# A change to a kernel

A Trainium2 kernel in raw Bass. Each change is traced through the code before it is run; then its result is given, and at the end why.

## The inputs

From the reference program:

~~~python
D_MODEL = 1024
BATCH = 1
SEQ = 512
DEPTH = 2
DEC_BATCH = 8
DEC_SEQ = 16
PAST_LEN = 128
CHUNK = 64
EPS = 1e-6
BRANCHES = 4
A_HEADS = 8
A_KV_HEADS = 2
A_GROUP = A_HEADS // A_KV_HEADS
A_HEAD_DIM = 64
WINDOW = 128
A_WIN_CHUNKS = WINDOW // CHUNK
A_SCALE = A_HEAD_DIM ** -0.5
N_BUCKETS = 32
MAX_DISTANCE = 128
POOL_WINDOWS = (2, 4, 8, 16)
POOL_GROUPS = 4
POOL_GROUP_DIM = 128
POOL_WIDTH = POOL_GROUPS * POOL_GROUP_DIM
POOL_HIST = max(POOL_WINDOWS) - 1
C_HEADS = 8
C_Q_RANK = 256
C_KV_RANK = 128
C_NOPE_DIM = 64
C_ROPE_DIM = 32
C_V_DIM = 64
C_SCALE = (C_NOPE_DIM + C_ROPE_DIM) ** -0.5
ROPE_BASE = 10000.0
Q_BLOCK = 128
CONV_WIDTH = 512
CONV_K = 31
D_FF = -(-8 * D_MODEL // (3 * 256)) * 256
IN_SIZES = (A_HEADS * A_HEAD_DIM, A_KV_HEADS * A_HEAD_DIM, A_KV_HEADS * A_HEAD_DIM, POOL_WIDTH,
            C_Q_RANK, C_KV_RANK, C_ROPE_DIM, 2 * CONV_WIDTH, BRANCHES * D_MODEL)
IN_COLS = sum(IN_SIZES)
kernel_name = 'hybrid_streaming_encoder_step'
~~~

The reference program's inputs, by name, type and shape:

~~~text
x_prompt: float32 [1, 512, 1024]
x_sample: float32 [8, 16, 1024]
cache_mla_ckv: float32 [2, 8, 128, 128]
cache_mla_kpe: float32 [2, 8, 128, 32]
cache_swa_k: float32 [2, 8, 128, 2, 64]
cache_swa_v: float32 [2, 8, 128, 2, 64]
state_pool: float32 [2, 8, 15, 512]
state_conv: float32 [2, 8, 30, 512]
norm_mix: float32 [2, 1024]
norm_ffn: float32 [2, 1024]
norm_final: float32 [1024]
w_in: float32 [2, 1024, 6816]
swa_sinks: float32 [2, 8]
rel_bias: float32 [32, 8]
w_o_a: float32 [2, 512, 1024]
w_pool: float32 [2, 4, 128, 128]
pool_scale: float32 [2, 512]
w_o_b: float32 [2, 512, 1024]
c_q_norm: float32 [2, 256]
w_uq: float32 [2, 256, 768]
c_kv_norm: float32 [2, 128]
w_uk: float32 [2, 128, 512]
w_uv: float32 [2, 128, 512]
w_o_c: float32 [2, 512, 1024]
conv_w: float32 [2, 31, 512]
conv_b: float32 [2, 512]
conv_ln_g: float32 [2, 512]
conv_ln_b: float32 [2, 512]
w_o_d: float32 [2, 512, 1024]
w_out: float32 [2, 1024, 1024]
w_ff_gate: float32 [2, 1024, 2816]
w_ff_up: float32 [2, 1024, 2816]
w_ff_down: float32 [2, 2816, 1024]
~~~

## The kernel

This version passes the check below. Parts that the changes do not touch are left out, as marked.

~~~python
import math
from contextlib import ExitStack
import concourse.bass as bass
import numpy as np
from concourse import mybir
F32 = mybir.dt.float32
F32R = mybir.dt.float32r
ACT = mybir.ActivationFunctionType
ALU = mybir.AluOpType
AX = mybir.AxisListType
P = 128
L = 2
# ... lines 13 to 122 left out
        add(a, 0, HW, F_SUM2)
        add(b, 0, HW)
        add(a, 1, HW, F_SUM1)
        loads.append((UW, first, sums))
        add(b, 0, HW, F_SUM4)
        add(b, 1, HW)
        loads.append((UW, plain, sums))
    t = 0
    for c, n in enumerate(FF_CHUNKS):
        for pair in range(n // 2):
            if c == 0 and pair == 0:
                for _ in range(4):
                    unit(KT)
            else:
                quad()
                quad()
        for _ in range(KT):
            unit(n)
    return ops, loads, quads, units, plain, sums
FF_OPS, FF_LOADS, FF_QUADS, FF_UNITS, N_PLAIN, N_SUMS = _ff_operands()
N_QUADS, N_FF_UNITS = len(FF_QUADS), len(FF_UNITS)
FF_STREAM = len(FF_LOADS) - KT
USES = FF_G0 + N_FF_UNITS // 2
class Signal:
    def __init__(self, sem, per_layer, credit=0):
        self.sem, self.per, self.credit = sem, per_layer, credit
    def at(self, layer, k):
        return layer * self.per + (k + self.credit)
def encoder(nc, io):
    ctx = ExitStack()
    with ctx:
        base = -(-nc.sbuf_base // 64) * 64
        def sb(name, shape, dt, offset):
            size = -(-int(np.prod(shape[1:])) * 4 // 32) * 32
            assert base + offset + size <= nc.sbuf_usable_end, (name, offset + size)
            return nc.alloc_sbuf_tensor_at(name, shape, dt, offset=base + offset), offset + size
        at = 0
        h_hi, at = sb("h_hi", [P, KT, T], F32R, at)
        h_lo, at = sb("h_lo", [P, KT, T], F32R, at)
        w_raw, w_hi, w_lo = [None] * 2, [None] * 2, [None] * 2
        raw, t_sum = [None] * 4, [None] * 4
        for s in range(2):
            w_raw[s], at = sb(f"w_raw{s}", [P, UW], F32, at)
            raw[s] = w_raw[s]
        for s in range(2):
            w_hi[s], at = sb(f"w_hi{s}", [P, UW], F32R, at)
            w_lo[s], at = sb(f"w_lo{s}", [P, UW], F32R, at)
            if s == 0:
                raw[2], _ = sb("w_raw2", [P, UW], F32, at - 2 * UW * 4)
                raw[3], _ = sb("w_raw3", [P, UW], F32, at - UW * 4)
            else:
                t_sum[F_SUM3], _ = sb("w_sum3", [P, HW], F32, at - 2 * UW * 4)
                t_sum[F_SUM2], _ = sb("w_sum2", [P, HW], F32, at - 2 * UW * 4 + HW * 4)
                t_sum[F_SUM4], _ = sb("w_sum4", [P, HW], F32, at - UW * 4)
        x, at = sb("x", [P, KT, T], F32, at)
        ident, at = sb("ident", [P, P], F32, at)
        ones, at = sb("ones", [P, P], F32, at)
        dup, at = sb("dup", [64, P], F32, at)
        cs, at = sb("cos_sin", [P, T], F32, at)
        bias_p_at = at
        bias_p, at = sb("bias_prompt", [P, 4, P], F32, at)
        bias_s, at = sb("bias_sample", [P, SKEYS], F32, at)
        vec, at = sb("vec", [P, NVEC], F32, at)
# ... lines 186 to 191 stand in the diff
        t2 = [t2a, t2b]
        sq_at = at
        sq0, at = sb("square0", [P, T], F32, at)
        sq1, at = sb("square1", [P, T], F32, at)
        sq = [sq0, sq1]
        rstd, at = sb("rstd", [P, T], F32, at)
        ff_at = at
        wuq, at = sb("w_uq", [P, 2, NH * P], F32, at)
        wuk, at = sb("w_uk", [P, NH, P], F32, at)
        wuv, at = sb("w_uv", [P, NH * 64], F32, at)
        wpl_at = at
        wpl, at = sb("w_pool", [P, 4, P], F32, at)
        kTs_at = at
        kTs, at = sb("k_sample", [P, NB, SKEYS], F32, at)
        Vs_at = at
        Vs, at = sb("v_sample", [SKEYS, NB, P], F32, at)
        ccT, at = sb("ckv_cache_t", [P, NB, PAST], F32, at)
        cct, at = sb("ckv_cache_tok", [P, NB, P], F32, at)
        kpc, at = sb("kpe_cache", [P, NB, PAST], F32, at)
        ntk, at = sb("ckv_new_tok", [P, NB, P], F32, at)
        R = at
        o = R
        y, o = sb("conv_out", [P, 4, T], F32, o)
        cvp, oe = sb("conv_prompt", [P, 4, CH + NP], F32, o)
        cvs, oe = sb("conv_sample", [P, 4, NB, CH + NQ], F32, oe)
        pool_at = oe
        pbp, oe = sb("pool_prompt", [P, 4, PH + NP], F32, oe)
        pbs, q_at = sb("pool_sample", [P, 4, NB, PH + NQ], F32, oe)
        qT, o = sb("q_window", [P, 4 * T], F32, q_at)
        kT, o = sb("k_window", [P, 2, NP], F32, o)
        v_at = o
        vT, o = sb("v_window", [P, T], F32, o)
        ckvT, o = sb("ckv", [P, T], F32, o)
        kper_at = o
        kper, o = sb("kpe_raw", [64, T], F32, o)
        cq_at = o
        cq, o = sb("cq", [P, 2, T], F32, o)
        v_tok = [sb("v_tok_0", [P, NH * 64], F32, bias_p_at)[0], sb("v_tok_1", [P, NH * 64], F32, Vs_at)[0],
                 sb("v_tok_2", [P, NH * 64], F32, Vs_at + NP * 4)[0], sb("v_tok_3", [P, NH * 64], F32, kTs_at)[0]]
        o_lo, o = sb("o_lo", [P, 4, T], F32R, R)
        o_hi, o = sb("o_hi", [P, 4, T], F32R, o)
        kpeT, o = sb("kpe", [P, T], F32, o)
        small, o = sb("softmax_stats", [P, 64], F32, o)
        assert o <= pool_at
        vwin = [sb("v_tok0", [P, 4, P], F32, kper_at)[0], sb("v_tok1", [P, 4, P], F32, wpl_at)[0]]
        oc, _ = sb("o_window_sample", [P, 512], F32, v_at)
        kh, qh = [None] * 2, [None] * 2
        kh[0], o = sb("k_head0", [P, NP], F32, q_at)
        kh[1], o = sb("k_head1", [P, NP], F32, o)
        qh[0], o = sb("q_head0", [P, NP], F32, o)
        qh[1], o = sb("q_head1", [P, NP], F32, o)
        qls, o = sb("q_latent_sample", [P, NB, NH, NQ], F32, o)
        qps, o = sb("q_sample", [P, NB, NH, NQ], F32, o)
        assert o <= v_at + T * 4
        cout, o = sb("o_latent_heads", [P, 4, T], F32, pool_at)
        wukt, o = sb("w_uk_t", [P, NH * 64], F32, o)
        assert o <= q_at
        oTs, _ = sb("o_latent_sample", [P, NH, NS], F32, cq_at)
        pws = t2b
        pw0s = pws[:, 0:NB * (PH + NQ)].rearrange("p (b t) -> p b t", b=NB)
        pw1s = pws[:, NB * (PH + NQ):2 * NB * (PH + NQ)].rearrange("p (b t) -> p b t", b=NB)
        S, PT = [sq0, sq1], [t2b, rstd]
        macc = x
# ... lines 255 to 268 left out
        ah, al, af = [None] * 7, [None] * 7, [None] * 7
        for n in range(4, 7):
            ah[n], o = sb(f"act_hi{n}", [P, 4, HALF], F32R, o)
            af[n], _ = sb(f"act{n}", [P, 4, HALF], F32, o)
# ... lines 273 to 275 left out
        for n in range(4):
            ah[n], _ = sb(f"act_hi{n}", [P, 4, HALF], F32R, n * 4 * HALF * 4)
            af[n], _ = sb(f"act{n}", [P, 4, HALF], F32, (4 + n) * 4 * HALF * 4)
            al[n], _ = sb(f"act_lo{n}", [P, 4, HALF], F32R, (4 + n) * 4 * HALF * 4)
        late, _ = sb("act_late", [P, 4, HALF], F32, sq_at)
        A11, S3, S2, A12, S1, A22, S4 = range(7)
# ... lines 282 to 491 left out
        def _(eng):
            eng.sem_inc(w_split.sem, w_split.credit)
            eng.sem_inc(lo_plain.sem, lo_plain.credit)
            for l in range(L):
                def split(pair, s, width):
                    eng.wait_ge(w_loaded[s].sem, w_loaded[s].at(l, pair * 16 + 16))
                    for part, cols in enumerate(parts(width)):
# ... lines 499 to 503 left out
                        eng.tensor_tensor(w_lo[s][:, cols], w_raw[s][:, cols],
                                          w_hi[s][:, cols].bitcast(F32), ALU.subtract).then_inc(w_split.sem, 1)
# ... lines 506 to 512 left out
                for n, op in enumerate(FF_OPS):
                    if op.summed is None:
                        src, hi, lo = ff_operand(n)
                        eng.wait_ge(op_high.sem, op_high.at(l, n + 1))
                        eng.tensor_tensor(lo, src, hi.bitcast(F32), ALU.subtract).then_inc(lo_plain.sem, 1)
        @block.tensor
        def _(eng):
# ... lines 520 to 553 left out
            for l in range(L):
# ... lines 555 to 908 left out
                def quad(q, units):
                    n, pair, up = FF_QUADS[q], q // 2, q % 2
                    def act(i):
                        if q == 0:
                            eng.wait_ge(n_split.sem, n_split.at(l, i + 1))
                        return i
                    if units:
                        psum(0, FF_G0 + units // 2)
                    elif up:
                        eng.wait_ge(gate_act.sem, gate_act.at(l, 4 * pair + 1))
                    else:
                        eng.wait_ge(up_first.sem, up_first.at(l, pair))
                    block_product(n, QX, act(A11), True)
                    if units:
                        psum(1, FF_G0 + units // 2)
                    else:
                        eng.wait_ge(p_sum.sem, p_sum.at(l, 2 * q - 1))
                    block_product(n + 1, QW, act(S3), True)
                    eng.wait_ge(p_copy.sem, p_copy.at(l, 5 * q + 1))
                    block_product(n + 2, QY, act(S2), False)
                    block_product(n + 3, QX, act(A12), False)
                    eng.wait_ge(p_copy.sem, p_copy.at(l, 5 * q + 3))
                    block_product(n + 4, QV, act(S1), False)
                    block_product(n + 5, QZ, act(A22), False)
                    eng.wait_ge(p_copy.sem, p_copy.at(l, 5 * q + 5))
                    block_product(n + 6, QV, act(S4), False)
                def hu_tile(k):
                    return hu_hi[:, k, :], hu_lo[:, k, :]
                ff_unit(0, hu_tile, h_tile(2 * KT))
                layer_norm_sum(l, 1)
                eng.matmul(QZ, hu_hi[:, 0, 0:P], hu_hi[:, 0, 0:HALF], start=True, stop=True)
                for u in range(1, 4):
                    ff_unit(u, hu_tile)
                u = 4
                for c, size in enumerate(FF_CHUNKS):
                    for pair in ff_pairs(c):
                        q = 2 * pair - 2
                        quad(q, u if pair == ff_pairs(c)[0] else 0)
                        quad(q + 1, 0)
                    first, pair = sum(FF_CHUNKS[0:c]), ff_pairs(c)[-1]
                    for m in range(KT):
                        if m == 0:
                            eng.wait_ge(up_first.sem, up_first.at(l, pair))
                            eng.wait_ge(ff_value.sem, ff_value.at(l, 2 * pair + 2))
                        if m == 1:
                            eng.wait_ge(p_copy.sem, p_copy.at(l, 5 * (2 * pair - 1) + 4))
                            eng.wait_ge(p_sum.sem, p_sum.at(l, 2 * (2 * pair - 1) + 1))
                        ff_unit(u, f_slot, (lambda k: eng.wait_ge(ff_ready.sem, ff_ready.at(l, first + k + 1)))
                                if m == 0 else None)
                        u += 1
            layer_norm_sum(L, 0)
        def filled(eng, l, name):
            eng.wait_ge(side.sem, side.at(l, BANK[name][0]))
            return B[BANK[name][1]]
        def freed(name):
            return b_free[BANK[name][1]].sem
        @block.scalar
        def _(eng):
            for b in range(4, 8):
                eng.sem_inc(b_free[b].sem, 1)
            eng.sem_inc(outs.sem, 1)
            eng.wait_ge(eps_set, 1)
            def square_x(l, a, k):
# ... lines 972 to 977 stand in the diff
                    eng.activation(rstd[:, cols], bank[:, 0:HALF], ACT.Sqrt, bias=eps[:, :], scale=1.0 / width)\
                       .then_inc(freed(name(hf)), 1)
            def h_high(l, a, k):
                eng.wait_ge(t_ready.sem, t_ready.at(l, KT * a + k + 1))
                dst = hu_hi if a else h_hi
                eng.activation(dst[:, k, :], t2[k % 2][:, :], ACT.Copy).then_inc(hi_ready.sem, 1)
            def x_ready(l):
                for s in range(2):
                    eng.wait_ge(g_free[s].sem, g_free[s].at(l, 0))
# ... lines 987 to 992 stand in the diff
                              relv[:, :].unsqueeze(1).to_broadcast([NH, 16, RELW])).then_inc(rel_parked, 16)
            for l in range(L):
                x_ready(l)
                eng.wait_ge(t_ready.sem, t_ready.at(l, 0))
                stds(l, lambda hf: ("norm", 0, hf), DM)
                eng.wait_ge(outs.sem, outs.at(l, 0))
                eng.dma_start(cvs[:, :, :, :].rearrange("p g b t -> p (g b) t"), layer_of(io["conv_hist"], l))\
                   .then_inc(hist_loaded.sem, 16)
                eng.dma_start(pbs[:, :, :, :].rearrange("p g b t -> p (g b) t"), layer_of(io["pool_hist"], l))\
                   .then_inc(hist_loaded.sem, 16)
                for k in range(KT):
                    h_high(l, 0, k)
                eng.wait_ge(rel_parked, 16 * 4)
                scr = io["rel_scr"].tensor
                row, plane = RELW - 1, CHUNK * RELW
                for hh in range(2):
                    eng.dma_start(bias_p[64 * hh:64 * hh + 64, :, :],
                                  bass.AP(scr, hh * plane + 63, [[row, 64], [2 * plane, 4], [1, P]]))\
                       .then_inc(bias_loaded.sem, 16)
                for h in range(NH):
                    eng.dma_start(bias_s[NQ * h:NQ * h + NQ, :],
                                  bass.AP(scr, h * plane + 63, [[row, NQ], [1, SKEYS]])).then_inc(bias_loaded.sem, 16)
                def take(u):
                    eng.wait_ge(unit_done.sem, unit_done.at(l, u + 1))
                    return G[u % 2], g_free[u % 2].sem
                for i in range(4):
                    g, free = take(2 * i)
                    eng.wait_ge(g_free[1].sem, g_free[1].at(l, 2 * i))
                    for hf, cols in halves:
                        eng.activation(sg[:, cols], g[:, hf, 0:HALF], ACT.Sigmoid).then_inc(free, 1)
                eng.wait_ge(hist_loaded.sem, hist_loaded.at(l, 32))
                for i in range(4):
                    g, free = take(8 + i)
                    eng.activation(pbp[:, i, PH:PH + HALF], g[:, 0, 0:HALF], ACT.Copy).then_inc(free, 1)
                    eng.activation(pbp[:, i, PH + HALF:PH + NP], g[:, 1, 0:PT1], ACT.Copy)
                    eng.activation(pbs[:, i, :, PH:PH + NQ], heads(g[:, 1, PT1:HALF]), ACT.Copy).then_inc(free, 1)
                read_unit(eng, l, 7)
                out = lambda name: layer_of(io[name], l)
                eng.dma_start(out("o_conv_p"), cvp[:, :, NP:NP + CH]).then_inc(hist_out.sem, 16)
                eng.dma_start(out("o_conv_s"), cvs[:, :, :, :].rearrange("p g b t -> p (g b) t"))\
                   .then_inc(hist_out.sem, 16)
                read_unit(eng, l, 10)
                read_unit(eng, l, 11)
                eng.dma_start(out("o_pool_p"), pbp[:, :, NP:NP + PH]).then_inc(hist_out.sem, 16)
                eng.dma_start(out("o_pool_s"), pbs[:, :, :, :].rearrange("p g b t -> p (g b) t"))\
                   .then_inc(hist_out.sem, 16)
                def copy_unit(u, dst, rows=P):
                    g, free = take(u)
                    for hf, cols in halves:
                        eng.activation(dst[0:rows, cols], g[0:rows, hf, 0:HALF], ACT.Copy).then_inc(free, 1)
                eng.dma_start(io["x_park"], x[:, :, :]).then_inc(x_parked.sem, 16)
                copy_unit(12, ckvT)
                copy_unit(13, kper, 64)
                copy_unit(14, cq[:, 0, :])
                copy_unit(15, cq[:, 1, :])
                g, free = take(16)
                for kv, part in enumerate((slice(0, 64), slice(64, 128))):
                    ins = eng.activation(kT[part, kv, 0:HALF], g[part, 0, 0:HALF], ACT.Copy)
                    eng.activation(kT[part, kv, HALF:NP], g[part, 1, 0:PT1], ACT.Copy)
                ins.then_inc(free, 1)
                eng.activation(kTs[:, :, 64:SKEYS], heads(g[:, 1, PT1:HALF]), ACT.Copy).then_inc(free, 1)
                copy_unit(17, vT)
                def queries_out(t):
# ... lines 1056 to 1201 left out
                    if h + 1 < NH:
                        keys(h + 1)
                    merge_gate(2 * KT + h)
                    turn(2)
                    if h + 1 < NH:
                        sample_queries(h + 1)
                    turn(3)
                    part = slice(64 * (h % 2), 64 * (h % 2) + 64)
                    bank = filled(eng, l, ("Cv", h))
                    eng.activation(cout[part, h // 2, 0:NP], bank[part, :], ACT.Copy).then_inc(freed(("Cv", h)), 1)
                def s_out(b):
                    bank = filled(eng, l, ("Sv", b))
                    eng.activation(oTs[:, :, NQ * b:NQ * b + NQ], heads(bank[:, 0:P]), ACT.Copy)\
                       .then_inc(freed(("Sv", b)), 1)
                c_exp(4 * NH, ("Ss", 0), SK)
                for b in range(NB):
                    if b + 1 < NB:
                        c_exp(4 * NH + b + 1, ("Ss", b + 1), SK)
                    bank = filled(eng, l, ("St", b))
                    eng.activation(PT[b % 2][:, 0:2 * P], bank[:, 0:2 * P], ACT.Copy).then_inc(freed(("St", b)), 1)
                    if b:
                        s_out(b - 1)
                s_out(NB - 1)
                bank = filled(eng, l, "Su")
                eng.activation(cout[:, :, NP:T], bank[:, :].rearrange("p (t q) -> p t q", t=4), ACT.Copy)\
                   .then_inc(freed("Su"), 1)
                evacuated(eng, l, ("Cv", NH - 2))
                evacuated(eng, l, ("Cv", NH - 1))
                evacuated(eng, l, "Su")
                branch_high(BRANCH_C, lambda t: cout[:, t, 0:NP], lambda t: cout[:, t, NP:T])
                eng.wait_ge(outs.sem, outs.at(l, 16 * 4))
                for s in range(2):
                    with eng.Fori(4 * s, 4 * s + 4) as m:
                        merge_gate(m + 3 * KT)
                        eng.wait_ge(merged.sem, merged.at(l, m + (3 * KT + 1)))
                        eng.activation(m_hi[:, bass.ds(m, 1), :], macc[:, bass.ds(m, 1), :], ACT.Copy)\
                           .then_inc(hi_ready.sem, 1)
                    tiles = slice(4 * s, 4 * s + 4)
                    eng.wait_ge(h_ready.sem, h_ready.at(l, KT + 4 * s + 4))
                    eng.wait_ge(x_parked.sem, x_parked.at(l, 16))
                    eng.dma_start(x[:, tiles, :], io["x_park"][:, tiles, :]).then_inc(x_back[s].sem, 16)
                def x_added(k, p0):
                    eng.wait_ge(g_free[k % 2].sem, g_free[k % 2].at(l, 2 * (p0 + k // 2) + 2))
                def cast(n):
                    op = FF_OPS[n]
                    if n >= RING:
                        eng.wait_ge(op_done.sem, op_done.at(l, n - RING + 1))
                    if op.summed is None:
                        eng.wait_ge(ff_loaded[op.load % 4].sem, ff_loaded[op.load % 4].at(l, 16 * (op.load // 4 + 1)))
                    else:
                        q = max(k for k in range(N_QUADS) if FF_QUADS[k] <= n)
                        eng.wait_ge(t_made.sem, t_made.at(l, 4 * q + op.summed + 1))
                    src, hi, _ = ff_operand(n)
                    eng.activation(hi, src, ACT.Copy).then_inc(op_high.sem, 1)
                for k in range(KT):
                    x_added(k, A_UNITS // 2 + M_PAIRS)
                    square_x(l, 0, k)
                    h_high(l, 1, k)
                    if k == 5:
                        cast(0)
                        cast(1)
                    elif k == 6:
                        cast(2)
# ... lines 1265 to 1270 stand in the diff
                def silu(t):
                    eng.wait_ge(g_free[0].sem, g_free[0].at(l, 2 * (FF_G0 + t) + 2))
                    eng.activation(sg[:, :], sg[:, :], ACT.Silu).then_inc(ff_scaled.sem, 1)
                def f_high(t, src, slot):
                    eng.wait_ge(ff_value.sem, ff_value.at(l, t + 1))
                    eng.activation(f_slot(slot)[0], src, ACT.Copy).then_inc(ff_high.sem, 1)
                def act_high(n, made):
                    eng.wait_ge(n_step.sem, n_step.at(l, made))
                    eng.activation(ah[n][:, :, :], af[n][:, :, :], ACT.Copy).then_inc(n_high.sem, 1)
                cast(6)
                cast(7)
                silu(0)
                cast(8)
                act_high(A11, 4)
                cast(9)
                f_high(0, t2[1][:, :], 0)
                act_high(S3, 9)
                cast(10)
                silu(1)
                cast(11)
                act_high(S2, 15)
                act_high(A12, 19)
                act_high(S1, 14)
                act_high(A22, 13)
                act_high(S4, 20)
                cast(12)
                def copied(src, dst):
                    eng.activation(dst, src, ACT.Copy).then_inc(p_copy.sem, 1)
                def silu_block(src, dst):
                    eng.activation(dst, src, ACT.Silu).then_inc(gate_act.sem, 1)
                lo_half, hi_half = halves[0][1], halves[1][1]
                def quad(q, units):
                    n, pair, up = FF_QUADS[q], 1 + q // 2, q % 2
                    def done(i):
                        eng.wait_ge(op_done.sem, op_done.at(l, n + i + 1))
                    done(0)
                    if units:
                        eng.wait_ge(g_free[1].sem, g_free[1].at(l, 2 * (FF_G0 + units // 2)))
                    copied(QX, QY)
                    cast(n + 5)
                    if q == 0:
                        f_high(1, t2[1][:, :], 1)
                    done(1)
                    if q:
                        eng.wait_ge(p_sum.sem, p_sum.at(l, 2 * q))
                    copied(QW, QZ)
                    cast(n + 6)
                    done(2)
                    if not up and q:
                        eng.wait_ge(ff_value.sem, ff_value.at(l, 2 * pair))
                    copied(QY, QV)
                    copied(QY, u2)
                    cast(n + 7)
                    done(3)
                    if not up:
                        silu_block(QX, gb[0][:, lo_half])
                    cast(n + 8)
                    done(4)
                    copied(QV, u4)
                    cast(n + 9)
                    done(5)
                    if not up:
                        eng.wait_ge(p_sum.sem, p_sum.at(l, 2 * q + 1))
                        silu_block(gb[1][:, hi_half], gb[1][:, hi_half])
                    cast(n + 10)
                    done(6)
                    if not up:
                        silu_block(QV, gb[1][:, lo_half])
                        eng.wait_ge(p_sum.sem, p_sum.at(l, 2 * q + 2))
                        silu_block(gb[0][:, hi_half], gb[0][:, hi_half])
                    cast(n + 11)
                    if up:
                        for t in range(2):
                            f_high(2 * pair + t, fb[t][:, :], f_index(pair) + t)
                u = 4
                for c in range(len(FF_CHUNKS)):
                    for pair in ff_pairs(c):
                        quad(2 * pair - 2, u if pair == ff_pairs(c)[0] else 0)
                        quad(2 * pair - 1, 0)
                    for m in range(KT):
                        for part in range(2):
                            if FF_UNITS[u] + part + RING < len(FF_OPS):
                                cast(FF_UNITS[u] + part + RING)
                        if c == 2:
# ... lines 1355 to 1360 stand in the diff
            for k in range(KT):
                eng.wait_ge(final_t, k + 1)
                eng.dma_start(io["o_y"][k], t2[k % 2][:, :]).then_inc(final_out[k % 2], 16)
        @block.vector
        def _(eng):
            for s in range(2):
                eng.sem_inc(g_free[s].sem, 1)
            eng.sem_inc(t_ready.sem, 1)
            eng.sem_inc(h_ready.sem, 1)
            eng.sem_inc(lo_sum.sem, lo_sum.credit)
            eng.memset(eps[:, :], EPS).then_inc(eps_set, 1)
            eng.wait_ge(rel_product, 1)
            eng.tensor_copy(relv[:, :], B[7][0:NH, 0:RELW]).then_inc(rel_copied, 1)
            def scaled(l, n, name):
                evacuated(eng, l, name(0))
                evacuated(eng, l, name(1))
                eng.reciprocal(rstd[:, :], rstd[:, :]).then_inc(rstd_ready.sem, 1)
                eng.wait_ge(rstd_ready.sem, rstd_ready.at(l, n + 1))
            def h_low(l, a, k):
                eng.wait_ge(hi_ready.sem, hi_ready.at(l, 2 * KT * a + k + 1))
                hi, lo = (hu_hi, hu_lo) if a else (h_hi, h_lo)
                eng.tensor_tensor(lo[:, k, :], t2[k % 2][:, :], hi[:, k, :].bitcast(F32), ALU.subtract)\
                   .then_inc(h_ready.sem, 1)
            def add_square(l, a, k):
                if k == 0:
                    return
                eng.wait_ge(sq_ready.sem, sq_ready.at(l, 7 + KT * a + k + 1 if a >= 0 else k + 1 - KT))
                if k > 1:
                    eng.wait_ge(sq_added.sem, sq_added.at(l, a * (KT - 1) + k - 1))
                eng.tensor_tensor(ssum[:, :], sq[0][:, :] if k == 1 else ssum[:, :], sq[k % 2][:, :], ALU.add)\
                   .then_inc(sq_added.sem, 1)
            for k in range(KT):
                add_square(0, -1, k)
            for l in range(L):
                eng.wait_ge(vec_loaded.sem, vec_loaded.at(l, 16))
                scaled(l, 0, lambda hf: ("norm", 0, hf))
                for k in range(KT):
                    if k >= 2:
                        eng.wait_ge(h_ready.sem, h_ready.at(l, k - 1))
                    gain = vec[:, V_GMIX + k:V_GMIX + k + 1]
                    eng.scalar_tensor_tensor(t2[k % 2][:, :], x[:, k, :], gain, rstd[:, :], ALU.mult, ALU.mult)\
                       .then_inc(t_ready.sem, 1)
                    if k:
                        h_low(l, 0, k - 1)
                h_low(l, 0, KT - 1)
                eng.wait_ge(rel_parked, 16 * 4)
                eng.wait_ge(loaded, 16 * 5)
                eng.memset(cvp[:, :, 0:CH], 0.0).then_inc(hist_zeroed.sem, 1)
                eng.memset(pbp[:, :, 0:PH], 0.0).then_inc(hist_zeroed.sem, 1)
                eng.memset(ntk[:, :, :], 0.0).then_inc(pads.sem, 1)
                eng.memset(kT[64:128, 0, :], 0.0).then_inc(pads.sem, 1)
                eng.memset(kT[0:64, 1, :], 0.0).then_inc(pads.sem, 1)
                def glu(i):
                    eng.wait_ge(unit_done.sem, unit_done.at(l, 2 * i + 2))
                    read_unit(eng, l, 2 * i)
                    if i == 0:
                        eng.wait_ge(hist_loaded.sem, hist_loaded.at(l, 32))
                    g = G[1]
                    eng.tensor_tensor(cvp[:, i, CH:CH + HALF], sg[:, 0:HALF], g[:, 0, 0:HALF], ALU.mult)\
                       .then_inc(g_free[1].sem, 1)
                    eng.tensor_tensor(cvp[:, i, CH + HALF:CH + NP], sg[:, HALF:NP], g[:, 1, 0:PT1], ALU.mult)
                    eng.tensor_tensor(cvs[:, i, :, CH:CH + NQ], heads(sg[:, NP:T]), heads(g[:, 1, PT1:HALF]), ALU.mult)\
                       .then_inc(g_free[1].sem, 1)
# ... lines 1424 to 1467 left out
                def pool(g):
# ... lines 1469 to 1483 left out
                    eng.scalar_tensor_tensor(res[:, 0:NP], src[0][:, PH:PH + NP], w, pbp[:, g, PH:PH + NP],
                                             ALU.mult, ALU.subtract).then_inc(pool_step.sem, 1)
                    eng.scalar_tensor_tensor(heads(res[:, NP:T]), src[1][:, :, PH:PH + NQ], w, pbs[:, g, :, PH:PH + NQ],
                                             ALU.mult, ALU.subtract).then_inc(pool_step.sem, 1)
# ... lines 1488 to 1493 left out
                    eng.tensor_tensor(res[:, 0:16], res[:, 0:16], pbp[:, g, PH:PH + 16], ALU.subtract)\
# ... lines 1495 to 1513 left out
                def branch_low(br, prompt, sample):
                    for t in range(4):
                        eng.wait_ge(o_high.sem, o_high.at(l, 4 * br + t + 1))
                        eng.tensor_tensor(as_part(br, o_lo[:, t, 0:NP]), prompt(t),
                                          as_part(br, o_hi[:, t, 0:NP].bitcast(F32)), ALU.subtract)
                        eng.tensor_tensor(o_lo[:, t, NP:T], sample(t), o_hi[:, t, NP:T].bitcast(F32), ALU.subtract)\
# ... lines 1520 to 1538 left out
                for t in range(4):
                    eng.wait_ge(o_high.sem, o_high.at(l, t + 1))
                    eng.tensor_tensor(o_lo[:, t, :], y[:, t, :], o_hi[:, t, :].bitcast(F32), ALU.subtract)\
# ... lines 1542 to 1552 left out
                def a_front(j):
# ... lines 1554 to 1570 left out
                    eng.tensor_tensor(s, s, mx.unsqueeze(2).to_broadcast([P, 4, w]), ALU.subtract)\
                       .then_inc(a_shift.sem, 1)
                    eng.tensor_tensor(sd, sink, mx, ALU.subtract).then_inc(a_sinkd.sem, 1)
# ... lines 1574 to 1657 left out
                with eng.Fori(0, KT) as m:
                    merge(m + 3 * KT, m)
                    eng.wait_ge(hi_ready.sem, hi_ready.at(l, m + (KT + 1)))
                    eng.tensor_tensor(m_lo[:, bass.ds(m, 1), :], macc[:, bass.ds(m, 1), :],
                                      m_hi[:, bass.ds(m, 1), :].bitcast(F32), ALU.subtract).then_inc(h_ready.sem, 1)
# ... lines 1663 to 1680 left out
                def weight_sums(q, fourth):
                    n = FF_QUADS[q]
                    a, b = raw[FF_OPS[n].load % 4], raw[FF_OPS[n + 3].load % 4]
                    b11, b12, b21, b22 = a[:, 0:HW], a[:, HW:UW], b[:, 0:HW], b[:, HW:UW]
                    t1, t2_, t3, t4 = b12, t_sum[F_SUM2][:, :], t_sum[F_SUM3][:, :], t_sum[F_SUM4][:, :]
                    def made(k):
                        eng.wait_ge(t_made.sem, t_made.at(l, 4 * q + k))
                    def split_before(k):
                        eng.wait_ge(lo_sum.sem, lo_sum.at(l, FF_OPS[FF_QUADS[q - 1] + k].count if q else 0))
                    if fourth:
                        made(2)
                        split_before(5)
                        eng.tensor_tensor(t4, b21, t2_, ALU.subtract).then_inc(t_made.sem, 1)
                        return
                    for k in (0, 3):
                        load = FF_OPS[n + k].load
                        eng.wait_ge(ff_loaded[load % 4].sem, ff_loaded[load % 4].at(l, 16 * (load // 4 + 1)))
                    split_before(1)
                    eng.tensor_tensor(t3, b22, b12, ALU.subtract).then_inc(t_made.sem, 1)
                    made(1)
                    split_before(2)
                    eng.tensor_tensor(t2_, t3, b11, ALU.add).then_inc(t_made.sem, 1)
                    made(2)
                    eng.tensor_tensor(t1, b12, b11, ALU.subtract).then_inc(t_made.sem, 1)
                def sum_low(n):
                    src, hi, lo = ff_operand(n)
                    eng.wait_ge(op_high.sem, op_high.at(l, n + 1))
                    eng.tensor_tensor(lo, src, hi.bitcast(F32), ALU.subtract).then_inc(lo_sum.sem, 1)
                weight_sums(0, False)
                weight_sums(0, True)
                scaled(l, 4, lambda hf: ("norm", 1, hf))
                def gate_out(t):
                    eng.wait_ge(op_done.sem, op_done.at(l, FF_UNITS[2 * t] + 2))
                    if t:
                        eng.wait_ge(g_free[1].sem, g_free[1].at(l, 2 * (FF_G0 + t)))
                    for hf, cols in halves:
                        eng.tensor_tensor(sg[:, cols], rstd[:, cols], G[0][:, hf, 0:HALF], ALU.mult)\
                           .then_inc(g_free[0].sem, 1)
                def up_out(t):
                    eng.wait_ge(op_done.sem, op_done.at(l, FF_UNITS[2 * t + 1] + 2))
                    eng.wait_ge(ff_scaled.sem, ff_scaled.at(l, t + 1))
                    for hf, cols in halves:
                        eng.tensor_tensor(t2[0][:, cols], sg[:, cols], G[1][:, hf, 0:HALF], ALU.mult)\
                           .then_inc(g_free[1].sem, 1)
                    eng.wait_ge(g_free[1].sem, g_free[1].at(l, 2 * (FF_G0 + t) + 2))
                    eng.tensor_tensor(t2[1][:, :], t2[0][:, :], rstd[:, :], ALU.mult).then_inc(ff_value.sem, 1)
                def f_low(t, src, slot):
                    eng.wait_ge(ff_high.sem, ff_high.at(l, t + 1))
                    hi, lo = f_slot(slot)
                    eng.tensor_tensor(lo, src, hi.bitcast(F32), ALU.subtract).then_inc(ff_ready.sem, 1)
                def act_block(dst, k0, cols):
                    for k in range(4):
                        eng.scalar_tensor_tensor(dst[:, k, :], x[:, k0 + k, cols],
                                                 vec[:, V_GFFN + k0 + k:V_GFFN + k0 + k + 1], rstd[:, cols],
                                                 ALU.mult, ALU.mult).then_inc(n_step.sem, 1)
                def act_sum(dst, left, right, op, made):
                    eng.wait_ge(n_step.sem, n_step.at(l, made))
                    eng.tensor_tensor(dst, left, right, op).then_inc(n_step.sem, 1)
                def act_low(n):
                    eng.wait_ge(n_high.sem, n_high.at(l, n + 1))
                    eng.tensor_tensor(al[n][:, :, :], af[n][:, :, :], ah[n][:, :, :].bitcast(F32), ALU.subtract)\
                       .then_inc(n_split.sem, 1)
                lo_half, hi_half = halves[0][1], halves[1][1]
                gate_out(0)
                act_block(af[A11], 0, lo_half)
# ... lines 1746 to 1764 stand in the diff
                    eng.tensor_tensor(dst, src, other, ALU.add).then_inc(p_sum.sem, 1)
                def quad(q, more):
                    n, pair, up = FF_QUADS[q], 1 + q // 2, q % 2
                    out = fb if up else gb
                    def done(i):
                        eng.wait_ge(op_done.sem, op_done.at(l, n + i + 1))
                    def gated(i, k):
                        eng.wait_ge(gate_act.sem, gate_act.at(l, 4 * (pair - 1) + k))
                    if more:
                        weight_sums(q + 1, False)
                    sum_low(n + 5)
                    if more:
                        weight_sums(q + 1, True)
                    if q == 0:
                        f_low(1, t2[1][:, :], 1)
                    if up:
                        done(3)
                        gated(0, 1)
                        eng.tensor_tensor(fb[0][:, lo_half], gb[0][:, lo_half], QX, ALU.mult).then_inc(up_first.sem, 1)
                    if more:
                        sum_low(n + 8)
                    eng.wait_ge(p_copy.sem, p_copy.at(l, 5 * q + 5))
                    summed(QW, u4, out[1][:, hi_half])
                    if up:
                        gated(1, 2)
                        eng.wait_ge(p_sum.sem, p_sum.at(l, 2 * q + 1))
                        eng.tensor_tensor(fb[1][:, hi_half], fb[1][:, hi_half], gb[1][:, hi_half], ALU.mult)
                    if more:
                        sum_low(n + 9)
                    done(5)
                    summed(QZ, u2, out[0][:, hi_half])
                    if up:
                        gated(0, 4)
                        eng.wait_ge(p_sum.sem, p_sum.at(l, 2 * q + 2))
                        eng.tensor_tensor(fb[0][:, hi_half], fb[0][:, hi_half], gb[0][:, hi_half], ALU.mult)\
                           .then_inc(ff_value.sem, 1)
                        done(6)
                        eng.tensor_tensor(fb[1][:, lo_half], gb[1][:, lo_half], QV, ALU.mult).then_inc(ff_value.sem, 1)
                    if more:
                        sum_low(n + 11)
                    if up:
                        for t in range(2):
                            f_low(2 * pair + t, fb[t][:, :], f_index(pair) + t)
                def add_down(u, m):
                    eng.wait_ge(op_done.sem, op_done.at(l, FF_UNITS[u] + 2))
                    for hf, cols in halves:
                        eng.tensor_tensor(x[:, m, cols], G[u % 2][:, hf, 0:HALF], x[:, m, cols], ALU.add)\
                           .then_inc(g_free[u % 2].sem, 1)
                u = 4
                for c in range(len(FF_CHUNKS)):
                    for pair in ff_pairs(c):
                        quad(2 * pair - 2, True)
                        quad(2 * pair - 1, pair != ff_pairs(c)[-1])
                    after = 2 * ff_pairs(c)[-1]
                    for m in range(KT):
                        add_down(u, m)
                        u += 1
                        if c == 2:
                            if m:
                                add_square(l, 1, m - 1)
                        elif m == 5:
                            weight_sums(after, False)
                            weight_sums(after, True)
                        elif m == 6:
                            sum_low(FF_QUADS[after] + 1)
                            sum_low(FF_QUADS[after] + 2)
                        elif m == 7:
                            sum_low(FF_QUADS[after] + 4)
# ... lines 1833 to 1965 left out
~~~

## The check

Each version is built for the chip and then run in the instruction-level simulator with its race detector on. The run must end, and the outputs must be finite and agree with the reference within bounds. A version can fail by a data race, a semaphore race, a deadlock, NaN or inf, wrong values, a read of memory that it has not written, or a refusal by the build. The simulator fills memory that was never written with NaN and refuses most reads of bytes that still belong to an earlier tile.

## Change 1, to the kernel above

~~~diff
--- before.py
+++ after.py
@@ -186,6 +186,7 @@
         gfin, at = sb("gain_final", [P, KT], F32, at)
         pinv, at = sb("pool_first", [P, 4, 16], F32, at)
         eps, at = sb("eps", [P, 1], F32, at)
+        unused, at = sb("unused", [P, 1], F32, at)
         sg, at = sb("gate", [P, T], F32, at)
         t2a, at = sb("prod0", [P, T], F32, at)
         t2b, at = sb("prod1", [P, T], F32, at)
@@ -972,6 +973,8 @@
                 if k >= 2:
                     eng.wait_ge(sq_added.sem, sq_added.at(l, a * (KT - 1) + max(1, k - 2)))
                 eng.activation(sq[k % 2][:, :], x[:, k, :], ACT.Square).then_inc(sq_ready.sem, 1)
+            def sqrt_table():
+                eng.activation(unused[:, :], eps[:, :], ACT.Sqrt)
             def stds(l, name, width):
                 for hf, cols in halves:
                     bank = filled(eng, l, name(hf))
@@ -987,6 +990,7 @@
             for k in range(KT):
                 eng.wait_ge(x_loaded[k], 16)
                 square_x(0, -1, k)
+            sqrt_table()
             eng.wait_ge(rel_copied, 1)
             for q in range(CHUNK // 16):
                 eng.dma_start(io["rel_scr"][:, 16 * q:16 * q + 16, :],
@@ -1265,6 +1269,7 @@
                         cast(3)
                     elif k == 7:
                         cast(4)
+                sqrt_table()
                 cast(5)
                 eng.wait_ge(ln_scaled.sem, ln_scaled.at(l, 4))
                 stds(l, lambda hf: ("norm", 1, hf), DM)
@@ -1355,6 +1360,7 @@
                             x_added(m, USES - KT // 2)
                             square_x(l, 1, m)
                         u += 1
+                sqrt_table()
             x_ready(L)
             eng.wait_ge(t_ready.sem, t_ready.at(L, 0))
             stds(L, lambda hf: ("norm", 0, hf), DM)
@@ -1746,19 +1752,21 @@
                 up_out(0)
                 act_block(late, 0, hi_half)
                 act_sum(af[S3][:, :, :], af[A11][:, :, :], late[:, :, :], ALU.subtract, 8)
+                act_low(A11)
                 f_low(0, t2[1][:, :], 0)
                 gate_out(1)
+                act_low(S3)
+                sum_low(FF_QUADS[0] + 1)
                 act_block(af[A22], 4, hi_half)
                 act_sum(af[S1][:, :, :], late[:, :, :], af[A22][:, :, :], ALU.add, 13)
+                up_out(1)
                 act_sum(af[S2][:, :, :], af[S1][:, :, :], af[A11][:, :, :], ALU.subtract, 14)
                 act_block(af[A12], 4, lo_half)
+                act_low(S2)
+                sum_low(FF_QUADS[0] + 2)
+                act_low(A12)
                 act_sum(af[S4][:, :, :], af[A12][:, :, :], af[S2][:, :, :], ALU.subtract, 19)
-                act_low(A11)
-                act_low(S3)
-                up_out(1)
-                sum_low(FF_QUADS[0] + 1)
-                sum_low(FF_QUADS[0] + 2)
-                for n in (S2, A12, S1, A22, S4):
+                for n in (S1, A22, S4):
                     act_low(n)
                 sum_low(FF_QUADS[0] + 4)
                 def summed(src, other, dst):
~~~

### Trace

1. Hunks in the diff's order.
 - Allocation: a `[P, 1]` F32 tensor `unused` after `eps`. `sb` rounds it to 32 bytes, so `sg` and everything later moves up 32 bytes per partition.
 - ScalarE helper `sqrt_table`: reads `eps`, writes `unused`, increments nothing.
 - Three calls: after the first squares, before `cast(5)`, and at the end of each layer.
 - VectorE, feed-forward start: `act_low(A11)`, `act_low(S3)`, `act_low(S2)`, `act_low(A12)`, `sum_low` of +1 and +2, and `up_out(1)` move earlier, among the `act_sum` calls. Semaphores include `n_high`, `n_split`, `op_high`, `lo_sum`, `g_free[1]`, `ff_value`; buffers include `af`, `al`, `late`, `t2`.

2. `unused`: is it read, and is `eps` defined? Nothing printed reads `unused`. ScalarE passes `eng.wait_ge(eps_set, 1)` before any `square_x`, and VectorE's memset of `eps` increments `eps_set`. A Sqrt activation with F32 operands also stands in `stds`. Growth is 32 bytes; the total cannot be formed from the printed lines. Aliased offsets such as `sq_at` are taken from `at` and move together. The calls lie far apart, and ScalarE passes waits between them that rest on its own work after the earlier call. This hunk looks sound.

3. Does the new VectorE order deadlock against ScalarE? The first four units take two operands each (`FF_UNITS[2 * t] + 2`), so they are operands 0..7 and `FF_QUADS[0]` = 8. RING is not printed; `done(0)` ahead of `cast(n + 5)` fits 5. ScalarE order is cast 6, 7, `silu(0)`, cast 8, `act_high(A11, 4)`, cast 9, `f_high(0)`, `act_high(S3, 9)`, cast 10, `silu(1)`, cast 11, `act_high(S2, 15)`, `act_high(A12, 19)`.
 - `act_low(A11)` waits `n_high` 1. That needs `silu(0)`, fed by `gate_out(0)`, and `n_step` 4; both are earlier on VectorE. Cast 8 then needs operand 3 done, which `up_out(0)` already waited for.
 - `f_low(0)` needs cast 9, hence operand 4, which starts once `gate_out(0)` frees G[0].
 - `act_low(S3)` needs `n_step` 9, already made. `sum_low(9)` needs `op_high` 10, from cast 9.
 - `up_out(1)` needs `ff_scaled` 2 from `silu(1)`, after cast 10 (operand 5 done) and `gate_out(1)`.
 - `act_low(S2)` needs `n_step` 15 and cast 11 (operand 6, whose bank `up_out(0)` freed). `act_low(A12)` needs `n_step` 19.
 Every producer precedes its wait, so no cycle appears. `lo_sum` is still raised in the order 9, 10, 12.

4. `up_out(1)` rewrites `t2[1]`. Is its old value still needed? `f_high(0)` reads it on ScalarE; `f_low(0)` waits `ff_high` 1 and stands earlier on VectorE, and `up_out(1)` waits on its own later `g_free[1]` increments before writing `t2[1]`. Closed.

5. Where does `act_low(n)` write, and do later sums read it? For n in 0..3:
 `af[n], _ = sb(f"act{n}", [P, 4, HALF], F32, (4 + n) * 4 * HALF * 4)`
 `al[n], _ = sb(f"act_lo{n}", [P, 4, HALF], F32R, (4 + n) * 4 * HALF * 4)`
 The offsets are identical. `A11, S3, S2, A12, S1, A22, S4 = range(7)`, so A11, S3, S2 and A12 are these four. `act_low` therefore replaces the full value in place with the residue `af - ah`. Each must follow the last read of that `af`.

6. Counts of `n_step`: A11 4, late 8, S3 9, A22 13, S1 14, S2 15, A12 19, S4 20. Reads after the move:
 - S3 reads A11 before `act_low(A11)`: sound. S1 reads `late` and A22, untouched.
 - `act_sum(af[S2][:, :, :], af[S1][:, :, :], af[A11][:, :, :], ALU.subtract, 14)` runs after `act_low(A11)`. It subtracts A11's residue, so S2 becomes about S1 instead of S1 − A11. Its wait for 14 is raised by S1, itself after `act_low(A11)`, so this access is ordered but wrong.
 - `act_sum(af[S4]..., af[A12], af[S2], ..., 19)` runs after `act_low(S2)` and `act_low(A12)`, so both inputs are residues.

7. Is the S4 read ordered behind `act_low(A12)`? That instruction writes the `af[A12]` bytes and increments `n_split`. The next VectorE instruction is S4's sum, waiting only `n_step` 19, a value `act_block(af[A12], 4, lo_half)` raised before `act_low(A12)` even began. No wait on `n_split` stands on VectorE. The Trainium skill's Vector engine page states that the pipeline drain does not make a same-engine read-after-write safe, and that a tail can be read stale without a semaphore. The code itself waits on its own `n_step` for such dependencies. So a write and a read of the same bytes go unordered, in layer 0 and again in layer 1.

8. Weighing. Allocation, table calls and wait order hold. The moved `act_low` calls break the in-place layout: S2 and S4 get wrong inputs on every schedule, and the S4 sum also reads A12's bytes with nothing ordering it after their rewrite. Wrong values would show only in the comparison at the end; the race detector meets the unordered pair during the run. The forecast is a data race on the `act3`/`act_lo3` bytes, with wrong values as the fallback should same-engine order be accepted.

Verdict before the run: it fails with a data race (chance of passing: 3 in 100).

### Result

The version read memory that it had not written, or went out of bounds.

~~~text
RuntimeError: Attempt to read data for sbuf tensor act0_147 (id: 104) accessed memory that's potentially conflicting with
  - act_lo0_148 (line 158, 
~~~

## Trying a fix

Steps 5 and 6 found it: `act0_147` is `af[A11]` and `act_lo0_148` is `al[A11]`, one address, read by the S2 sum. The message is cut after line 158. A repair must place each in-place `act_low` after its value's last reader, for S2 and A12 too.

~~~diff
--- before.py
+++ after.py
@@ -1753,8 +1753,6 @@
                 act_block(late, 0, hi_half)
                 act_sum(af[S3][:, :, :], af[A11][:, :, :], late[:, :, :], ALU.subtract, 8)
-                act_low(A11)
                 f_low(0, t2[1][:, :], 0)
                 gate_out(1)
-                act_low(S3)
                 sum_low(FF_QUADS[0] + 1)
                 act_block(af[A22], 4, hi_half)
@@ -1763,9 +1761,11 @@
                 act_sum(af[S2][:, :, :], af[S1][:, :, :], af[A11][:, :, :], ALU.subtract, 14)
                 act_block(af[A12], 4, lo_half)
-                act_low(S2)
+                eng.wait_ge(n_step.sem, n_step.at(l, 15))
+                act_low(A11)
+                act_low(S3)
                 sum_low(FF_QUADS[0] + 2)
-                act_low(A12)
                 act_sum(af[S4][:, :, :], af[A12][:, :, :], af[S2][:, :, :], ALU.subtract, 19)
-                for n in (S1, A22, S4):
+                eng.wait_ge(n_step.sem, n_step.at(l, 20))
+                for n in (S2, A12, S1, A22, S4):
                     act_low(n)
                 sum_low(FF_QUADS[0] + 4)
~~~

A11 is now rewritten after the S2 sum, and S2 and A12 after the S4 sum; the waits for 15 and 20 complete those reads first. `n_split` keeps the order A11, S3, S2, A12, S1, A22, S4 that TensorE counts, and `lo_sum` keeps its order. Both awaited counts are raised earlier on VectorE, so no deadlock is added. The remaining risk lies in left-out lines: the SBUF total with `unused`, or an overlap that the early `up_out(1)` touches. Passing is likely. Chance of passing: 88 in 100.

The patched version passed the check.

The run confirms that the moved `act_low` calls were the fault; it was not made on a chip. The patch cures it. The early places of `act_low(S2)` and `act_low(A12)` are given up, and A11 and S3 split later than the change wanted. No printed line reads `af[S3]` as a source after `act_low(S3)`, so its early place was not itself a fault; it moves with A11 because TensorE counts `n_split` in that order. The waits for 15 and 20 order more than the fault asks: the S2 and S4 sums already stand earlier on VectorE than the writes over their inputs, and the kernel before the change has no wait for 20 before `act_low(S2)`. No run tested `sqrt_table` alone. The message prints no reader; the S2 sum is the one printed read of `af[A11]` that comes after `act_low(A11)` and before `af[A11]` is written again.

## Why change 1 failed

The deciding rule is the check's stated one: most reads of bytes that still belong to an earlier tile are refused. The code supplies the aliasing, since `af[n]` and `al[n]` are two tensors at one offset for n in 0..3. In the kernel before the change, each `act_low` followed the S4 sum, and that order protected these lines.

A chip would be harmed by what the code does: S2 would subtract A11's residue, and S4 would combine residues (not run).

The trace in hindsight. Steps 5 and 6 found the cause. Step 6 was right that the S2 access is ordered but wrong. Step 8 then said wrong values "would show only in the comparison at the end", and forecast a data race. That assumed that an ordered read through an old name passes the simulator. The source and the residue are separate tensors, so an ordered read is refused too.

Step 8 also ranked the S4 read, on `act3`/`act_lo3`, first. In VectorE's order the S2 sum precedes `act_low(S2)`, `act_low(A12)` and the S4 sum, so the refusal comes earlier.

The S4 read that step 7 named as a second fault was not reached in the failing run. The patched version lacks it, since `act_low(A12)` there follows the S4 sum. The `n_step` counts recount correctly.

To carry over. When an in-place split is moved earlier and its source and result are two tensor names at one offset, list every later read of the source name that comes before that name is written again.
